# A change to a kernel

A Trainium2 kernel in raw Bass. Each change is traced through the code before it is run; then its result is given, and at the end why.

## The inputs

From the reference program:

~~~python
D_MODEL = 1024
BATCH = 1
SEQ = 2048
DEPTH = 1
CHUNK = 64
Q_BLOCK = 128
N_MIXERS = 3
D_FF = 4 * D_MODEL
EPS = 1e-6
A_HEADS = 8
A_HEAD_DIM = D_MODEL // (2 * A_HEADS)
A_V_DIM = 2 * A_HEAD_DIM
POOL_WINDOWS = (2, 4, 8, 16)
POOL_GROUP = D_MODEL // len(POOL_WINDOWS)
C_HEADS = 8
C_HEAD_DIM = D_MODEL // C_HEADS
C_KV_HEADS = 2
IDX_HEADS = 8
IDX_DIM = 64
TOPK_MAX = 256
C_SPLIT_SIZES = (C_HEADS * C_HEAD_DIM, C_KV_HEADS * C_HEAD_DIM, C_KV_HEADS * C_HEAD_DIM,
                 IDX_HEADS * IDX_DIM, IDX_DIM, IDX_HEADS)
C_IN = sum(C_SPLIT_SIZES)
kernel_name = "hybrid_diffattn_pool_dsa_trunk"
_drawn_inputs = setup_inputs
def setup_inputs(seed: int = 0) -> dict:
    key = jax.random.key(seed)
    ks = jax.random.split(key, 24)
    f32 = jnp.float32
    nA, nB, nC = _n_layers_of(0), _n_layers_of(1), _n_layers_of(2)
    def w(k, shape, fan_in, gain=1.0):
        return jax.random.normal(k, shape, f32) * (gain * fan_in ** -0.5)
    def g(k, shape):
        return 1.0 + 0.02 * jax.random.normal(k, shape, f32)
    def lam(k, shape):
        return 0.1 * jax.random.normal(k, shape, f32)
    return {
        "x": jax.random.normal(ks[0], (BATCH, SEQ, D_MODEL), f32),
        "norm1_g": g(ks[1], (DEPTH, D_MODEL)),
        "norm2_g": g(ks[2], (DEPTH, D_MODEL)),
        "a_w_in": w(ks[3], (nA, D_MODEL, 3 * D_MODEL), D_MODEL),
        "a_q_norm_g": g(ks[4], (nA, A_HEAD_DIM)),
        "a_k_norm_g": g(ks[5], (nA, A_HEAD_DIM)),
        "a_lambda_q1": lam(ks[6], (nA, A_HEAD_DIM)),
        "a_lambda_k1": lam(ks[7], (nA, A_HEAD_DIM)),
        "a_lambda_q2": lam(ks[8], (nA, A_HEAD_DIM)),
        "a_lambda_k2": lam(ks[9], (nA, A_HEAD_DIM)),
        "a_subln_g": g(ks[10], (nA, A_V_DIM)),
        "a_w_out": w(ks[11], (nA, A_HEADS * A_V_DIM, D_MODEL), A_HEADS * A_V_DIM, 0.5),
        "b_w_group": w(ks[12], (nB, len(POOL_WINDOWS), POOL_GROUP, POOL_GROUP), POOL_GROUP),
        "b_scale": g(ks[13], (nB, D_MODEL)),
        "c_w_in": w(ks[14], (nC, D_MODEL, C_IN), D_MODEL),
        "c_q_norm_g": g(ks[15], (nC, C_HEAD_DIM)),
        "c_k_norm_g": g(ks[16], (nC, C_HEAD_DIM)),
        "c_w_out": w(ks[17], (nC, C_HEADS * C_HEAD_DIM, D_MODEL), C_HEADS * C_HEAD_DIM, 0.5),
        "mlp_w1": w(ks[18], (DEPTH, D_MODEL, D_FF), D_MODEL),
        "mlp_w2": w(ks[19], (DEPTH, D_FF, D_MODEL), D_FF, 0.5),
    }
def setup_inputs(seed=0):
    import zlib
    import numpy as np
    out = dict(_drawn_inputs(seed))
    spreads = {}
    factors = {'norm1_g': 3.651,
     'norm2_g': 4.854,
     'a_q_norm_g': 7.743,
     'a_k_norm_g': 6.673,
     'a_lambda_q1': 5.427,
     'a_lambda_k2': 8.0,
     'a_subln_g': 6.43}
    for name, (base, spread) in spreads.items():
        noise = np.random.default_rng([zlib.crc32(name.encode()), seed]).standard_normal(out[name].shape)
        drawn = base * np.exp(spread * noise) if base else spread * noise
        out[name] = __import__('jax').numpy.asarray(drawn.astype(out[name].dtype))
    for name, factor in factors.items():
        out[name] = (out[name] * factor).astype(out[name].dtype)
    return out
~~~

## The kernel

This version passes the check below. Parts that the changes do not touch are left out, as marked.

~~~python
from contextlib import ExitStack
from dataclasses import dataclass
import concourse.bass as bass
from concourse import mybir
F32 = mybir.dt.float32
F32R = mybir.dt.float32r
BF16 = mybir.dt.bfloat16
ACT = mybir.ActivationFunctionType
ALU = mybir.AluOpType
AX = mybir.AxisListType
P = 128
S, D, DFF = 2048, 1024, 4096
H, DH = 8, 64
HD = 2 * DH
NT = S // P
KT = D // P
HALF = KT // 2
BANK = 512
TPB = BANK // P
EPS = 1e-6
SCALE = DH ** -0.5
LAMBDA_INIT = 0.2
MASKED = -1e30
# ... lines 24 to 29 stand in the diff
    return min(BANK, (t + 1) * P - bank * BANK)
def pieces_of(t, m):
    nb = banks_of(t)
    if nb == 1:
        return [(0, 1, 2 * m + t % 2)]
    if nb == 2:
        return [(0, 2, 2 * m)]
    if nb == 3:
        wide, narrow = (2, 0) if t % 2 else (0, 2)
        return [(2, 1, narrow + 1), (0, 2, wide)] if m else [(0, 2, wide), (2, 1, narrow)]
    return [(0, 2, 0), (2, 2, 2)]
def piece_keys(t, first, banks):
# ... lines 42 to 52 left out
def split(a):
    return a // NT, a % NT
def group_count(a, n):
    h, t = split(a)
# ... lines 57 to 59 left out
def piece_count(a, m, k):
    h, t = split(a)
# ... lines 62 to 64 left out
def wide_count(a, m, k):
    h, t = split(a)
    return 2 * (h * WIDE + sum(count_of(i) for i in range(t) if count_of(i) > 1)) + m * count_of(t) + k + 1
def sums_through(a):
    h, t = split(a)
    return h * sum(count_of(i) > 1 for i in range(NT)) + sum(count_of(i) > 1 for i in range(t + 1))
def last_users():
    users, held = {}, {}
    for a in range(H * NT):
        for m in range(2):
            for k, (first, banks, place) in enumerate(pieces_of(a % NT, m)):
                users[a, m, k] = [held[b] for b in range(place, place + banks) if b in held]
                for b in range(place, place + banks):
                    held[b] = (a, m, k)
    return users
LAST_USERS = last_users()
# ... lines 81 to 90 stand in the diff
        o = [("o", t + 1, n) for n in range(2)] if t >= -1 else []
        if j >= BIG:
            order += qk + u + p + o
        else:
            order += p[:1] + p[1:2] + u + p[2:] + qk + o
    order += [("u", NT - OUT0 - 1, n) for n in range(2)]
    order += [("p", H * NT - 1, n) for n in range(banks_of(NT - 1))]
    order += [("o", NT - OUT0 + 1, n) for n in range(2)]
    for t in range(NT - OUT0 + 1, NT):
        order += [("u", t - 1, n) for n in range(2)]
        order += [("o", t + 1, n) for n in range(2)] if t + 1 < NT else []
    return order
# ... lines 103 to 112 left out
def stage_places():
    used, order, places = {}, {}, {}
    for t in range(NT):
# ... lines 116 to 127 left out
        for o in made_with(t):
            place = group[order.get(group, 0) % len(group)]
            order[group] = order.get(group, 0) + 1
# ... lines 131 to 138 left out
def attention_engines(nc, ctx, x, norm1_g, w_in, q_g, k_g, lambdas, w_out, sub_g, norm2_g, o_dram, u_dram,
# ... lines 140 to 144 left out
    u_ring = at("u_ring", [P, US, 2, KT, P], F32R, 0)
# ... lines 146 to 154 left out
    w_hi = at("w_hi", [P, KT, 3 * HD], F32R, 172)
    w_lo = at("w_lo", [P, KT, 3 * HD], F32R, 184)
    w_out_hi = at("w_out_hi", [P, KT, D], F32R, 0)
    w_out_lo = at("w_out_lo", [P, KT, D], F32R, 32)
    w_out_raw = at("w_out_raw", [P, KT, D], F32, 32)
# ... lines 160 to 236 left out
    u_stored = [sem(f"u_stored{n}") for n in range(US)]
    u_loaded = [sem(f"u_loaded{n}") for n in range(US)]
    w_loaded = [sem(f"w_loaded{n}") for n in range(4)]
    w_hi_set, w_lo_set = sem("w_hi_set"), [sem(f"w_lo_set{n}") for n in range(4)]
    proj_half, qkv_kept = sem("proj_half"), sem("qkv_kept")
# ... lines 242 to 258 left out
    w_out_hi_set, w_out_lo_set = sem("w_out_hi_set"), sem("w_out_lo_set")
# ... lines 260 to 270 left out
    w_view = w_in.rearrange("(kt p) (s c) -> p kt s c", p=P, s=3)
    ALL = H * NT
# ... lines 273 to 284 left out
    def act_split_weights(act, hp, pieces):
        for n in pieces:
            if hp:
                act.wait_ge(proj_half, 2 * hp * NT - (1 if n < 2 else 0))
            act.wait_ge(w_loaded[n], (hp + 1) * 48)
            act.activation(w_piece(w_hi, n), raw_piece(n), ACT.Copy).then_inc(w_hi_set, 1)
    def low_weights(engine, hp, n):
        engine.wait_ge(w_hi_set, hp * 4 + n + 1)
        engine.tensor_tensor(w_piece(w_lo, n), raw_piece(n), w_piece(w_hi, n).bitcast(F32), ALU.subtract)\
            .then_inc(w_lo_set[n], 1)
    def pe_project(pe, n, half, quarters=(0, 1)):
        hp, j = split(n)
        if quarters[0] == 0:
            if half == 0 and n:
                pe.wait_ge(qkv_kept, n)
            if j == 0:
                for piece in (2 * half, 2 * half + 1):
                    pe.wait_ge(w_lo_set[piece], hp + 1)
            if hp == 0:
                pe.wait_ge(u_lo_set, n + 1)
            else:
                pe.wait_ge(u_loaded[n % US], 16 * ((n - NT) // US + 1))
        u = u_ring[:, n % US]
        for q in quarters:
            for kt in range(half * HALF + q * 2, half * HALF + q * 2 + 2):
                for part, w in ((0, w_hi), (0, w_lo), (1, w_hi)):
                    last = pe.matmul(proj[:, 0:3 * HD], u[:, part, kt, :], w[:, kt, :],
                                     start=(kt == 0 and part == 0 and w is w_hi),
                                     stop=(kt == KT - 1 and part == 1))
        if quarters[-1] == 1:
            last.then_inc(proj_half, 1)
    def act_keep_qkv(act, n):
        act.wait_ge(proj_half, 2 * n + 2)
# ... lines 318 to 347 left out
    def act_v(act, n):
        hp, j = split(n)
# ... lines 350 to 353 left out
    def low_v(engine, n):
        hp, j = split(n)
# ... lines 356 to 383 left out
    def pe_turn_qk(pe, n):
        slot = slot_of("qk", n)
        pe.wait_ge(qk_normed, n + 1)
        wait_slot(pe, "qk", n)
# ... lines 388 to 393 left out
    def act_turned_qk(act, n):
        hp, j = split(n)
        slot, rows = slot_of("qk", n), slice(j * P, (j + 1) * P)
# ... lines 397 to 401 left out
    def dve_turned_qk(dve, n):
        hp, j = split(n)
        slot, rows, low = slot_of("qk", n), slice(j * P, (j + 1) * P), slice(DH, P)
# ... lines 405 to 411 left out
    def pe_scores(pe, a, m):
        h, t = split(a)
# ... lines 414 to 452 left out
    def act_exp(act, a, m, k):
        t, par = a % NT, a % 2
        if k == 0:
# ... lines 456 to 463 left out
            for tile, plane, place in ((BIG, 0, 8), (BIG, 1, 10), (BIG + 1, 0, 9)):
# ... lines 465 to 513 left out
    def pe_values(pe, a, n):
        h, t = split(a)
        g, nb, tiles = group_count(a, n), banks_of(t), bank_width(t, n) // P
# ... lines 517 to 556 left out
        act.wait_ge(o_rs_set, a + 1)
        act.activation(o_sum[:, par, :], o_sum[:, par, :], ACT.Copy, scale=o_rs[:, par:par + 1])\
           .then_inc(o_normed, 1)
    def store_output(sp, a):
        h, t = split(a)
        sp.wait_ge(o_normed, a + 1)
        sp.dma_start(o_dram[t * P:(t + 1) * P, h * HD:(h + 1) * HD], o_sum[:, a % 2, :])\
          .then_inc(o_stored[a % 2], 16)
    def load_u(sp, n):
        sp.wait_ge(proj_half, 2 * (n - US) + 2)
        if n - NT < US:
            sp.wait_ge(u_stored[n % US], 16 * (NT // US))
# ... lines 569 to 576 stand in the diff
        engine.wait_ge(w_out_hi_set, kt + 1)
        engine.tensor_tensor(w_out_lo[:, kt, :], w_out_raw[:, kt, :], w_out_hi[:, kt, :].bitcast(F32),
                             ALU.subtract).then_inc(w_out_lo_set, 1)
    def o_row(t):
        return p_all[:, 0, 0:D] if t == NT - 1 else o_in
    def load_o(sp, t):
# ... lines 583 to 589 stand in the diff
        else:
            sp.wait_ge(p_turned, groups_through(ALL - 2))
        a = ALL - NT + t if t < NT - 2 else ALL - 2 * NT + t
        cols = slice(0, D if t < NT - 2 else D - HD)
        sp.wait_ge(o_stored[a % 2], 16 * (a // 2 + 1))
# ... lines 595 to 600 stand in the diff
        sp.dma_start(xh[:, t % 2, :], x[t * P:(t + 1) * P, :]).then_inc(xr_loaded[t % 2], 16)
    def store_h(sp, t):
        sp.wait_ge(h_set, 2 * t + 2)
        sp.dma_start(h_dram[t * P:(t + 1) * P, :], xh[:, t % 2, :]).then_inc(h_stored[t % 2], 16)
    def store_u2(sp, t):
        pair = t // 2
        for o in made_with(t):
            sp.wait_ge(u2_lo_set, NP * pair + o + 1)
            factor = u_ops[pair // 4, FACTORS.index(MADE[o])].rearrange("k p i c -> i p k c")
            sp.dma_start(factor[pair % 4], stage(pair, o).bitcast(F32)).then_inc(u2_stored[STAGE[pair, o][0]], 16)
    def pe_turn_o(pe, t):
        if t == NT - 1:
# ... lines 613 to 615 left out
        for n in range(2):
            wait_slot(pe, "o", t, n)
            for c in range(HALF):
                kt = n * HALF + c
                rows = o_row(t)[:, kt * P:(kt + 1) * P]
                if t >= NT - 2 and kt == KT - 1:
# ... lines 622 to 630 left out
            act.activation(ot_hi[:, t % 2, n * BANK:(n + 1) * BANK], turn[:, slot_of("o", t, n), :], ACT.Copy,
                           scale=g_o[:, :]).then_inc(ot_hi_set, 1)
    def dve_turned_o(dve, t):
        for n in range(2):
            dve.wait_ge(ot_hi_set, 2 * t + n + 1)
            cols = slice(n * BANK, (n + 1) * BANK)
            dve.scalar_tensor_tensor(ot_lo[:, t % 2, cols], turn[:, slot_of("o", t, n), :], g_o[:, :],
                                     ot_hi[:, t % 2, cols].bitcast(F32), ALU.mult, ALU.subtract)\
               .then_inc(ot_lo_set, 1)
    def product_bank(t, d):
        return proj if t <= NT - OUT0 else scores[:, 2 * (t % 2) + d, :]
    def pe_product(pe, t, d, parts=(0, 1)):
# ... lines 643 to 649 stand in the diff
                pe.wait_ge(h_set, 2 * t + d)
            elif t <= NT - OUT0 + 2:
                pe.wait_ge(exp_done, scores_through(ALL - 1))
            else:
                pe.wait_ge(h_set, 2 * (t - 2) + d + 1)
# ... lines 655 to 660 stand in the diff
                                     stop=(kt == KT - 1 and o is ot_lo))
        if parts[-1] == 1:
            last.then_inc(multiplied, 1)
    def dve_residual(dve, t, d):
        part = xh[:, t % 2, d * BANK:(d + 1) * BANK]
        dve.wait_ge(multiplied, 2 * t + d + 1)
        dve.wait_ge(xr_loaded[t % 2], 16 * (t // 2 + 1))
        dve.tensor_tensor(part, product_bank(t, d)[:, 0:BANK], part, ALU.add).then_inc(h_set, 1)
    def act_square_h(act, t):
        act.wait_ge(h_set, 2 * t + 2)
        if t:
# ... lines 672 to 693 left out
    def pe_turn_u2(pe, t):
# ... lines 695 to 697 left out
        for n in range(2):
            if t < NT - 1:
                wait_slot(pe, "u", t, n)
            for c in range(HALF):
                kt = n * HALF + c
                last = pe.transpose(u2_bank(t, n)[:, c * P:(c + 1) * P], u2_nat[:, kt * P:(kt + 1) * P],
# ... lines 704 to 799 left out
    def sync(sp):
# ... lines 801 to 804 left out
        load_lambdas(sp)
        def store_u(j):
            sp.wait_ge(u_lo_set, j + 1)
            sp.dma_start(u_dram[j], u_ring[:, j % US].rearrange("p a k r -> p (a k r)").bitcast(F32))\
              .then_inc(u_stored[j % US], 16)
        for j in range(2, NT):
            sp.wait_ge(u_normed, j - 1)
            sp.dma_start(x_in[:, j % 2, :], x[j * P:(j + 1) * P, :]).then_inc(x_loaded[j % 2], 16)
            if j == 2:
                load_gains(sp)
            if BIG <= j < BIG + 4:
# ... lines 816 to 830 stand in the diff
                    sp.wait_ge(scored, scores_through(a - 1))
                else:
                    sp.wait_ge(pv_done, groups_through(a - 2))
                for kt in range(j * HALF, (j + 1) * HALF):
                    sp.dma_start(w_out_raw[:, kt, :], w_out[kt * P:(kt + 1) * P, :])\
                      .then_inc(w_out_loaded[j], 16)
            t = output_tile(h, j)
            if t >= 1:
                store_h(sp, t - 1)
            if t >= -1:
                load_o(sp, t + 1)
# ... lines 842 to 847 left out
        for t in range(NT - OUT0, NT):
# ... lines 849 to 859 left out
            if t == NT - 3:
# ... lines 861 to 863 left out
                for n in range(3):
                    mlp.load_u(sp, 0, n)
            if t == NT - 2:
                for place in (0, 2, 4, 6):
                    sp.wait_ge(u2_stored[place], 16 * STAGED[place])
                for n in range(3, 5):
                    mlp.load_u(sp, 0, n)
# ... lines 871 to 873 left out
        for n in range(5, NP):
            mlp.load_u(sp, 0, n)
        for par in range(2):
            sp.wait_ge(o_stored[par], 16 * (ALL // 2 - 1))
    def gpsimd(pool):
# ... lines 879 to 884 left out
        def x_factor(j):
            pool.wait_ge(x_squared, j + 1)
            pool.tensor_tensor(x_var[:, j % 2:j % 2 + 1], x_ss[:, j % 2:j % 2 + 1], eps[:, :], ALU.add)\
                .then_inc(x_var_set, 1)
            pool.wait_ge(x_var_set, j + 1)
            if j >= 2:
                pool.wait_ge(u_normed, j - 1)
            pool.tensor_tensor(x_rs[:, j % 2:j % 2 + 1], x_var[:, j % 2:j % 2 + 1],
                               minus_half[:, 0:1], ALU.pow).then_inc(x_rs_set, 1)
        pool.wait_ge(ident_set, 4)
        x_factor(0)
# ... lines 896 to 907 stand in the diff
            h, j = split(a)
# ... lines 909 to 943 stand in the diff
            pool_factor_h(pool, t)
            if t >= NT - 3:
                mlp.low_first_w1(pool, t - NT + 3)
        pool_factor_h(pool, NT - 1)
    def scalar(act):
        def x_square(j):
            act.wait_ge(x_loaded[j % 2], 16 * (j // 2 + 1))
            if j >= 1:
                act.wait_ge(x_squared, j)
            if j >= 2:
                act.wait_ge(x_var_set, j - 1)
            act.activation(x_junk, x_in[:, j % 2, :], ACT.Square, scale=D ** -0.5,
                           accum_out=x_ss[:, j % 2:j % 2 + 1]).then_inc(x_squared, 1)
        def high_u(j):
            act.wait_ge(u_turned, j + 1)
            if j >= US:
                act.wait_ge(proj_half, 2 * (j - US) + 2)
                act.wait_ge(u_stored[j % US], 16 * (j // US))
            act.activation(u_ring[:, j % US, 0].rearrange("p k r -> p (k r)"),
                           flat[:, (j % 2) * D:(j % 2 + 1) * D], ACT.Copy).then_inc(u_hi_set, 1)
        load_weights(act, 0, (2, 3))
        x_square(0)
        x_square(1)
        act_split_weights(act, 0, (0, 1))
# ... lines 968 to 990 stand in the diff
            act_turned_p(act, a - 1, 0)
            act_exp(act, a, 1, 0)
            act_square_output(act, a - 2)
            for g in range(1, nb):
                act_turned_p(act, a - 1, g)
            act_norm_output(act, a - 2)
            act_output_low(act, a - 1)
            act_square_output(act, a - 1)
            if n < ALL:
                act_keep_qkv(act, n)
                act_square_qk(act, n)
# ... lines 1002 to 1010 stand in the diff
            act_exp(act, a, 0, 0)
            if a:
                act_turned_p(act, a - 1, 0)
# ... lines 1014 to 1021 stand in the diff
                act_sums_u2(act, t - 1)
            if n < ALL:
                act_keep_qkv(act, n)
                act_square_qk(act, n)
                act_v(act, n)
            if n - 1 < ALL:
                act_turned_qk(act, n - 1)
# ... lines 1029 to 1037 stand in the diff
                act_square_h(act, t)
        def big_step(a, n, nb):
            h, j = split(a)
            t = output_tile(h, j)
            np = count_of(j)
            if j > BIG:
                act_output_low(act, a - 2)
            for k in range(np):
                act_exp(act, a, 0, k)
            if n - 1 < ALL:
                act_turned_qk(act, n - 1)
            if j > BIG:
# ... lines 1050 to 1057 stand in the diff
            act_exp(act, a, 1, 0)
            if n < ALL:
                act_keep_qkv(act, n)
            if nb > 2:
                act_turned_p(act, a - 1, 2)
            act_exp(act, a, 1, 1)
            if nb > 3:
                act_turned_p(act, a - 1, 3)
            if n < ALL:
                act_square_qk(act, n)
                act_v(act, n)
            act_norm_output(act, a - 2)
            if t >= 0:
# ... lines 1071 to 1088 stand in the diff
        act_turned_u2(act, t - 1)
        for g in range(4):
            act_turned_p(act, ALL - 1, g)
        act_norm_output(act, ALL - 2)
        act_sums_u2(act, t - 1)
        act_turned_o(act, t + 1)
        act_output_low(act, ALL - 1)
        act_square_output(act, ALL - 1)
        act_square_h(act, t)
        act_norm_output(act, ALL - 1)
        for t in range(NT - OUT0 + 1, NT):
            act_turned_u2(act, t - 1)
# ... lines 1101 to 1106 left out
    def vector(dve):
        def u_norm(j):
            dve.wait_ge(x_rs_set, j + 1)
            if j >= 2:
                dve.wait_ge(u_turned, j - 1)
            dve.scalar_tensor_tensor(u_nat[:, j % 2, :], x_in[:, j % 2, :], x_rs[:, j % 2:j % 2 + 1],
                                     g1_row, ALU.mult, ALU.mult).then_inc(u_normed, 1)
        def low_u(j):
            dve.wait_ge(u_hi_set, j + 1)
            dve.tensor_tensor(u_ring[:, j % US, 1].rearrange("p k r -> p (k r)"),
                              flat[:, (j % 2) * D:(j % 2 + 1) * D],
                              u_ring[:, j % US, 0].rearrange("p k r -> p (k r)").bitcast(F32),
                              ALU.subtract).then_inc(u_lo_set, 1)
# ... lines 1120 to 1129 left out
            dve.tensor_scalar(neg_lam[:, :], lam_d[:, :], LAMBDA_INIT, None, ALU.subtract)\
               .then_inc(lam_step, 1)
        dve.memset(qk_sq[:, :, DH:DH + 1], EPS).then_inc(eps_set, 1)
        dve.wait_ge(g1_loaded, 16)
        u_norm(0)
        u_norm(1)
        low_weights(dve, 0, 1)
        low_u(0)
        low_weights(dve, 0, 2)
        low_weights(dve, 0, 3)
        dve.memset(mask_l[:, :], 0.0).then_inc(consts_set, 1)
        dve.memset(mask_r[:, :], 0.0).then_inc(consts_set, 1)
# ... lines 1142 to 1161 stand in the diff
            dve_max(dve, a, 0, 0)
            dve_max(dve, a, 1, 0)
            dve_turned_p(dve, a - 1, 0)
            dve_output(dve, a - 2)
            for g in range(1, nb):
                dve_turned_p(dve, a - 1, g)
            dve_combine(dve, a)
            dve_output(dve, a - 1)
            if n < ALL:
                dve_sum_qk(dve, n)
# ... lines 1172 to 1178 stand in the diff
                dve_turned_p(dve, a - 1, g)
            if t >= 0:
                dve_residual(dve, t, 0)
            if t >= 1:
                dve_turned_u2(dve, t - 1)
            dve_combine(dve, a)
            if t >= 0:
# ... lines 1186 to 1191 stand in the diff
                dve_turned_qk(dve, n - 1)
            if a:
                dve_output(dve, a - 1)
            if t >= -1:
                dve_turned_o(dve, t + 1)
            if t >= 0:
                dve_norm_u2(dve, t)
        def big_step(a, n, nb):
            h, j = split(a)
            t = output_tile(h, j)
            for k in range(2):
                dve_max(dve, a, 0, k)
            if j > BIG:
                dve_output(dve, a - 2)
                dve_combine(dve, a - 1)
            if t >= 0:
                dve_residual(dve, t, 0)
            if t >= 1:
                dve_turned_u2(dve, t - 1)
            dve_max(dve, a, 1, 0)
            if n - 1 < ALL:
                dve_turned_qk(dve, n - 1)
            dve_turned_p(dve, a - 1, 0)
            dve_max(dve, a, 1, 1)
            if nb > 1:
                dve_turned_p(dve, a - 1, 1)
            if t >= 0:
                dve_residual(dve, t, 1)
            for g in range(2, nb):
                dve_turned_p(dve, a - 1, g)
            if t >= 0:
                dve_turned_o(dve, t + 1)
            if t >= 1:
                dve_sums_u2(dve, t - 1)
            if n < ALL:
                dve_sum_qk(dve, n)
            if t >= 0:
                dve_norm_u2(dve, t)
# ... lines 1230 to 1240 stand in the diff
        dve_residual(dve, t, 0)
        dve_turned_u2(dve, t - 1)
        for n in range(4):
            dve_turned_p(dve, ALL - 1, n)
        dve_sums_u2(dve, t - 1)
        dve_residual(dve, t, 1)
        dve_turned_o(dve, t + 1)
        dve_output(dve, ALL - 1)
        dve_norm_u2(dve, t)
        for t in range(NT - OUT0 + 1, NT):
            dve_residual(dve, t, 0)
            dve_turned_u2(dve, t - 1)
            if t + 1 < NT:
                dve_turned_o(dve, t + 1)
            dve_sums_u2(dve, t - 1)
            dve_residual(dve, t, 1)
            dve_norm_u2(dve, t)
    def tensor(pe):
        def turn_u(j):
            pe.wait_ge(u_normed, j + 1)
            if j >= 2:
                pe.wait_ge(u_lo_set, j - 1)
            for kt in range(KT):
                last = pe.transpose(scores[:, 2 * (j % 2) + kt // TPB, (kt % TPB) * P:(kt % TPB + 1) * P],
                                    u_nat[:, j % 2, kt * P:(kt + 1) * P], ident[:, :])
# ... lines 1266 to 1278 stand in the diff
            return range(nb - (2 if nb == TPB else 1), nb)
        def first_step(a, n, nb):
            pe_scores(pe, a, 0)
            pe_scores(pe, a, 1)
            for g in late_values(a - 2):
                pe_values(pe, a - 2, g)
            if n < ALL:
                pe_project(pe, n, 0)
            pe_turn_p(pe, a - 1, 0)
            pe_turn_p(pe, a - 1, 1)
            pe_values(pe, a - 1, 0)
            pe_turn_p(pe, a - 1, 2)
            pe_values(pe, a - 1, 1)
            if n < ALL:
                pe_project(pe, n, 1, (0,))
            pe_turn_p(pe, a - 1, 3)
            pe_values(pe, a - 1, 2)
            if n < ALL:
                pe_project(pe, n, 1, (1,))
            pe_values(pe, a - 1, 3)
            if n - 1 < ALL:
# ... lines 1300 to 1316 stand in the diff
            if t >= 0:
                pe_product(pe, t, 1)
            if n - 1 < ALL:
                pe_turn_qk(pe, n - 1)
            for g in range(nb):
                pe_values(pe, a - 1, g)
            if t >= -1:
                pe_turn_o(pe, t + 1)
        def big_step(a, n, nb):
            h, j = split(a)
            t = output_tile(h, j)
            pe_scores(pe, a, 0)
            if j > BIG:
                for g in late_values(a - 2):
                    pe_values(pe, a - 2, g)
            if n < ALL:
                pe_project(pe, n, 0)
            if n - 1 < ALL:
                pe_turn_qk(pe, n - 1)
            if t >= 0:
                pe_product(pe, t, 0)
                pe_turn_u2(pe, t - 1)
            pe_scores(pe, a, 1)
            if t >= 0:
                pe_product(pe, t, 1, (0,))
            pe_turn_p(pe, a - 1, 0)
            if n < ALL:
                pe_project(pe, n, 1, (0,))
            if nb > 1:
                pe_turn_p(pe, a - 1, 1)
            if n < ALL:
                pe_project(pe, n, 1, (1,))
            if t >= 0:
                pe_product(pe, t, 1, (1,))
            for g in range(late_values(a - 1)[0]):
                pe_values(pe, a - 1, g)
                if g + 2 < nb:
                    pe_turn_p(pe, a - 1, g + 2)
            if t >= 0:
                pe_turn_o(pe, t + 1)
# ... lines 1357 to 1367 stand in the diff
        t = NT - OUT0
        pe_product(pe, t, 0)
        pe_turn_u2(pe, t - 1)
        pe_turn_p(pe, last, 0)
        pe_turn_p(pe, last, 1)
        pe_product(pe, t, 1, (0,))
        pe_values(pe, last, 0)
        pe_turn_p(pe, last, 2)
        pe_values(pe, last, 1)
        pe_turn_p(pe, last, 3)
        pe_product(pe, t, 1, (1,))
        pe_values(pe, last, 2)
# ... lines 1380 to 1433 left out
class Mlp:
# ... lines 1435 to 1447 left out
    def w1_quarter(self, i, cols):
        return self.w1.rearrange("(kt p) f -> p kt f", p=P)[:, i * HALF:(i + 1) * HALF, cols]
# ... lines 1450 to 1452 left out
    def load_u(self, sp, chunk, n):
        sp.dma_start(self.u[n % NP].rearrange("p i a k r -> p (i a k r)").bitcast(F32),
                     self.u_ops[chunk, n // 2, n % 2].rearrange("p i c -> p (i c)"))\
          .then_inc(self.u_loaded[n % NP], 16)
# ... lines 1457 to 1467 left out
def mlp_engines(nc, ctx, h_dram, w1, w2, out, at, banks, mlp, last_tile):
# ... lines 1469 to 1552 left out
    def sync(sp):
# ... lines 1554 to 1572 left out
        def loads(b, it, chunk, first):
# ... lines 1574 to 1578 left out
            if not static(it, 0):
# ... lines 1580 to 1582 left out
                for n in range(NP):
                    sp.wait_ge(u_used, it * 2 * NP - NP + n + 1)
                    mlp.load_u(sp, chunk, n)
# ... lines 1586 to 1596 left out
            for n in range(NP, 2 * NP):
                sp.wait_ge(u_used, it * 2 * NP + n - NP + 1)
                mlp.load_u(sp, chunk, n)
# ... lines 1600 to 1813 left out
    def tensor(pe):
        def up(it, p):
            pe.wait_ge(w1_lo_set, it * NP + p + 1)
            if p == 0 and static(it, 0):
                pe.wait_ge(last_tile.o_summed, H * NT)
# ... lines 1819 to 1929 left out
~~~

## The check

Each version is built for the chip and then run in the instruction-level simulator with its race detector on. The run must end, and the outputs must be finite and agree with the reference within bounds. A version can fail by a data race, a semaphore race, a deadlock, NaN or inf, wrong values, a read of memory that it has not written, or a refusal by the build. The simulator fills memory that was never written with NaN and refuses most reads of bytes that still belong to an earlier tile.

## Change 1, to the kernel above

~~~diff
--- before.py
+++ after.py
@@ -24,6 +24,9 @@
 US = 4
 BIG = 8
 OUT0 = 4
+LEAD = 12
+SPLIT_AT = NT - LEAD - 1
+TURNED_WITH = ((1,), (2,), (3,), (4, 5), (6,), (7,), (8, 9), (10,), (11,), (12,), (13,), (14,), (15,))
 def banks_of(t):
     return t // TPB + 1
 def bank_width(t, bank):
@@ -81,10 +84,10 @@
 def output_tile(h, j):
     return j - OUT0 if h == H - 1 else -2
 def turn_order():
-    order = [("qk", n) for n in range(NT - 1)]
+    order = [("qk", n) for n in range(LEAD - 1)]
     for a in range(H * NT):
         h, j = split(a)
-        qk = [("qk", a + NT - 1)] if a + NT - 1 < H * NT else []
+        qk = [("qk", a + LEAD - 1)] if a + LEAD - 1 < H * NT else []
         p = [("p", a - 1, n) for n in range(banks_of((a - 1) % NT))] if a else []
         t = output_tile(h, j)
         u = [("u", t - 1, n) for n in range(2)] if t >= 1 else []
@@ -569,8 +572,7 @@
         sp.dma_start(u_ring[:, n % US].rearrange("p a k r -> p (a k r)").bitcast(F32), u_dram[n % NT])\
           .then_inc(u_loaded[n % US], 16)
     def high_w_out(act, kt):
-        if kt == 0:
-            act.wait_ge(proj_half, 2 * ALL)
+        act.wait_ge(proj_half, 2 * (ALL - US + kt // 2 + 1))
         act.wait_ge(w_out_loaded[kt // HALF], 16 * HALF)
         act.activation(w_out_hi[:, kt, :], w_out_raw[:, kt, :], ACT.Copy).then_inc(w_out_hi_set, 1)
     def low_w_out(engine, kt):
@@ -583,7 +585,6 @@
         if t == 0:
             for n in range(4):
                 sp.wait_ge(w_lo_set[n], H)
-            sp.wait_ge(proj_half, 2 * ALL)
             sp.dma_start(g2_row[:, :], norm2_g.to_broadcast([P, D])).then_inc(g2_loaded, 16)
         elif t < NT - 1:
             sp.wait_ge(o_turned, 2 * t)
@@ -595,6 +596,8 @@
         sp.dma_start(o_row(t)[:, cols], o_dram[t * P:(t + 1) * P, cols])\
           .then_inc(o_last_loaded if t == NT - 1 else o_loaded, 16)
     def load_x(sp, t):
+        if t == 0:
+            sp.wait_ge(proj_half, 2 * ALL)
         if t >= 2:
             sp.wait_ge(h_stored[t % 2], 16 * (t // 2))
             sp.wait_ge(u2_normed, t - 1)
@@ -643,7 +646,6 @@
         if parts[0] == 0:
             if d == 0:
                 pe.wait_ge(ot_lo_set, 2 * t + 2)
-                pe.wait_ge(w_out_lo_set, KT)
             if t == 0 and d == 0:
                 pe.wait_ge(qkv_kept, ALL)
             elif t <= NT - OUT0:
@@ -655,6 +657,8 @@
         cols = slice(d * BANK, (d + 1) * BANK)
         for part in parts:
             for kt in range(part * HALF, part * HALF + HALF):
+                if t == 0 and d == 0:
+                    pe.wait_ge(w_out_lo_set, kt + 1)
                 for o, w in ((ot_hi, w_out_hi), (ot_hi, w_out_lo), (ot_lo, w_out_hi)):
                     last = pe.matmul(product_bank(t, d)[:, 0:BANK], o[:, t % 2, kt * P:(kt + 1) * P], w[:, kt, cols],
                                      start=(kt == 0 and o is ot_hi and w is w_out_hi),
@@ -816,15 +820,12 @@
                 load_weights(sp, 1, (j - BIG,))
             store_u(j - 2)
         store_u(NT - 2)
-        load_u(sp, NT)
         store_u(NT - 1)
-        for n in range(NT + 1, NT + 3):
-            load_u(sp, n)
         for a in range(ALL):
             h, j = split(a)
-            if a + NT + 3 < ALL:
-                load_u(sp, a + NT + 3)
-            if j == 4 and h + 2 < H:
+            if NT <= a + LEAD + 3 < ALL:
+                load_u(sp, a + LEAD + 3)
+            if j == SPLIT_AT + 3 and h + 2 < H:
                 load_weights(sp, h + 2, range(4))
             if h == H - 1 and j < 2:
                 if j == 0:
@@ -896,12 +897,11 @@
         x_factor(1)
         low_weights(pool, 0, 0)
         x_factor(2)
-        for j in range(NT):
-            if j == NT - 1:
-                low_weights(pool, 1, 0)
+        for j in range(LEAD):
             pool_factor_qk(pool, j)
-            if j + 3 < NT:
-                x_factor(j + 3)
+            for t in TURNED_WITH[j]:
+                if t + 2 < NT:
+                    x_factor(t + 2)
             pool_norm_qk(pool, j)
             low_v(pool, j)
         def small_step(a, n):
@@ -909,35 +909,36 @@
             if j == 0 and a:
                 pool_output(pool, a - 2)
                 pool_output(pool, a - 1)
+            splits = j == SPLIT_AT and h + 1 < H
+            if splits:
+                low_weights(pool, h + 1, 0)
             if n < ALL:
                 pool_factor_qk(pool, n)
                 pool_norm_qk(pool, n)
                 low_v(pool, n)
+            if splits:
+                low_weights(pool, h + 1, 2)
             if j:
                 pool_output(pool, a - 1)
-            if h == H - 1 and j <= 3:
-                low_w_out(pool, 2 * j)
-                low_w_out(pool, 2 * j + 1)
+            if splits:
+                low_weights(pool, h + 1, 3)
+            if h == H - 1 and 1 <= j <= US:
+                low_w_out(pool, 2 * j - 2)
+                low_w_out(pool, 2 * j - 1)
             if output_tile(h, j) >= 0:
                 pool_factor_h(pool, output_tile(h, j))
         def big_step(a, n):
             h, j = split(a)
             if j > BIG:
                 pool_output(pool, a - 2)
-            if j == NT - 1 and h + 2 < H:
-                low_weights(pool, h + 2, 0)
-                low_weights(pool, h + 2, 1)
             if n < ALL:
                 pool_factor_qk(pool, n)
                 pool_norm_qk(pool, n)
                 low_v(pool, n)
-            if j == NT - 1 and h + 2 < H:
-                low_weights(pool, h + 2, 2)
-                low_weights(pool, h + 2, 3)
             if output_tile(h, j) >= 0:
                 pool_factor_h(pool, output_tile(h, j))
         for a in range(ALL):
-            (big_step if a % NT >= BIG else small_step)(a, a + NT)
+            (big_step if a % NT >= BIG else small_step)(a, a + LEAD)
         pool_output(pool, ALL - 2)
         pool_output(pool, ALL - 1)
         for t in range(NT - OUT0, NT - 1):
@@ -968,23 +969,21 @@
         high_u(0)
         act_split_weights(act, 0, (2, 3))
         act.wait_ge(eps_set, 1)
-        for j in range(NT):
-            if j + 2 < NT:
-                x_square(j + 2)
-            if j + 1 < NT:
-                high_u(j + 1)
+        for j in range(LEAD):
+            for t in TURNED_WITH[j]:
+                if t + 1 < NT:
+                    x_square(t + 1)
+                high_u(t)
             if j == 0:
                 act.wait_ge(lam_step, 1)
                 act.activation(lam_e[:, :], lam_s[:, :], ACT.Exp).then_inc(lam_step, 1)
                 act.activation(g_o[:, :], g_o_raw[:, :], ACT.Copy, scale=1.0 - LAMBDA_INIT)
-            if j == NT - 1:
-                act_split_weights(act, 1, (0, 1))
             act_keep_qkv(act, j)
             act_square_qk(act, j)
             act_v(act, j)
             if j:
                 act_turned_qk(act, j - 1)
-        act_split_weights(act, 1, (2, 3))
+        high_u(NT - 1)
         def first_step(a, n, nb):
             act_output_low(act, a - 2)
             act_exp(act, a, 0, 0)
@@ -1002,9 +1001,6 @@
                 act_v(act, n)
             if n - 1 < ALL:
                 act_turned_qk(act, n - 1)
-            if n >= ALL:
-                high_w_out(act, 0)
-                high_w_out(act, 1)
         def small_step(a, n, nb):
             h, j = split(a)
             t = output_tile(h, j)
@@ -1014,8 +1010,13 @@
             act_exp(act, a, 1, 0)
             for g in range(1, nb):
                 act_turned_p(act, a - 1, g)
+            if h == H - 1 and j == US:
+                high_w_out(act, KT - 2)
+                high_w_out(act, KT - 1)
             if t >= 1:
                 act_turned_u2(act, t - 1)
+            if j == SPLIT_AT and h + 1 < H:
+                act_split_weights(act, h + 1, (0, 1))
             if a >= 2:
                 act_norm_output(act, a - 2)
             if t >= 1:
@@ -1029,9 +1030,11 @@
             if a:
                 act_output_low(act, a - 1)
                 act_square_output(act, a - 1)
-            if h == H - 1 and 1 <= j <= 3:
-                high_w_out(act, 2 * j)
-                high_w_out(act, 2 * j + 1)
+            if j == SPLIT_AT and h + 1 < H:
+                act_split_weights(act, h + 1, (2, 3))
+            if h == H - 1 and 1 <= j < US:
+                high_w_out(act, 2 * j - 2)
+                high_w_out(act, 2 * j - 1)
             if t >= -1:
                 act_turned_o(act, t + 1)
             if t >= 0:
@@ -1050,8 +1053,6 @@
                 act_square_output(act, a - 2)
             if t >= 1:
                 act_turned_u2(act, t - 1)
-            if j == NT - 1 and h + 2 < H:
-                act_split_weights(act, h + 2, (0, 1))
             act_turned_p(act, a - 1, 0)
             if nb > 1:
                 act_turned_p(act, a - 1, 1)
@@ -1071,18 +1072,16 @@
                 act_turned_o(act, t + 1)
             if t >= 1:
                 act_sums_u2(act, t - 1)
-            if j == NT - 1 and h + 2 < H:
-                act_split_weights(act, h + 2, (2, 3))
             if t >= 0:
                 act_square_h(act, t)
         for a in range(ALL):
             nb = banks_of((a - 1) % NT) if a else 0
             if a % NT >= BIG:
-                big_step(a, a + NT, nb)
+                big_step(a, a + LEAD, nb)
             elif a and a % NT == 0:
-                first_step(a, a + NT, nb)
+                first_step(a, a + LEAD, nb)
             else:
-                small_step(a, a + NT, nb)
+                small_step(a, a + LEAD, nb)
         act_output_low(act, ALL - 2)
         act_square_output(act, ALL - 2)
         t = NT - OUT0
@@ -1142,20 +1141,17 @@
         dve.wait_ge(consts_set, 2)
         dve.memset(mask_l[0:1, 0:DH], 1.0).then_inc(consts_set, 1)
         dve.memset(mask_r[0:1, :], MASKED).then_inc(consts_set, 1)
-        for j in range(NT):
-            if j + 2 < NT:
-                u_norm(j + 2)
-            if j + 1 < NT:
-                low_u(j + 1)
+        for j in range(LEAD):
+            for t in TURNED_WITH[j]:
+                if t + 1 < NT:
+                    u_norm(t + 1)
+                low_u(t)
             if j == 0:
                 lambdas_and_gains()
-            if j == NT - 1:
-                low_weights(dve, 1, 1)
             dve_sum_qk(dve, j)
             if j:
                 dve_turned_qk(dve, j - 1)
-        low_weights(dve, 1, 2)
-        low_weights(dve, 1, 3)
+        low_u(NT - 1)
         dve.wait_ge(lam_step, 4)
         def first_step(a, n, nb):
             dve_combine(dve, a - 1)
@@ -1172,7 +1168,8 @@
             if n - 1 < ALL:
                 dve_turned_qk(dve, n - 1)
         def small_step(a, n, nb):
-            t = output_tile(*split(a))
+            h, j = split(a)
+            t = output_tile(h, j)
             dve_max(dve, a, 0, 0)
             dve_max(dve, a, 1, 0)
             for g in range(nb):
@@ -1186,6 +1183,8 @@
                 dve_residual(dve, t, 1)
             if t >= 1:
                 dve_sums_u2(dve, t - 1)
+            if j == SPLIT_AT and h + 1 < H:
+                low_weights(dve, h + 1, 1)
             if n < ALL:
                 dve_sum_qk(dve, n)
             if n - 1 < ALL:
@@ -1230,11 +1229,11 @@
         for a in range(ALL):
             nb = banks_of((a - 1) % NT) if a else 0
             if a % NT >= BIG:
-                big_step(a, a + NT, nb)
+                big_step(a, a + LEAD, nb)
             elif a and a % NT == 0:
-                first_step(a, a + NT, nb)
+                first_step(a, a + LEAD, nb)
             else:
-                small_step(a, a + NT, nb)
+                small_step(a, a + LEAD, nb)
         dve_output(dve, ALL - 2)
         dve_combine(dve, ALL - 1)
         t = NT - OUT0
@@ -1266,13 +1265,14 @@
             last.then_inc(u_turned, 1)
         pe.wait_ge(ident_set, 4)
         turn_u(0)
-        for j in range(NT):
-            if j + 1 < NT:
-                turn_u(j + 1)
+        for j in range(LEAD):
+            for t in TURNED_WITH[j]:
+                turn_u(t)
             pe_project(pe, j, 0)
             pe_project(pe, j, 1)
             if j:
                 pe_turn_qk(pe, j - 1)
+        turn_u(NT - 1)
         pe.wait_ge(consts_set, 4)
         def late_values(a):
             nb = banks_of(a % NT)
@@ -1300,17 +1300,20 @@
                 pe_turn_qk(pe, n - 1)
         def small_step(a, n, nb):
             t = output_tile(*split(a))
+            if a == 0:
+                pe_project(pe, n, 0)
+                pe_project(pe, n, 1)
             pe_scores(pe, a, 0)
             pe_scores(pe, a, 1)
             if a:
                 pe_turn_p(pe, a - 1, 0)
-            if n < ALL:
+            if a and n < ALL:
                 pe_project(pe, n, 0)
             if t >= 0:
                 pe_product(pe, t, 0)
             if nb > 1:
                 pe_turn_p(pe, a - 1, 1)
-            if n < ALL:
+            if a and n < ALL:
                 pe_project(pe, n, 1)
             if t >= 1:
                 pe_turn_u2(pe, t - 1)
@@ -1357,11 +1360,11 @@
         for a in range(ALL):
             nb = banks_of((a - 1) % NT) if a else 0
             if a % NT >= BIG:
-                big_step(a, a + NT, nb)
+                big_step(a, a + LEAD, nb)
             elif a and a % NT == 0:
-                first_step(a, a + NT, nb)
+                first_step(a, a + LEAD, nb)
             else:
-                small_step(a, a + NT, nb)
+                small_step(a, a + LEAD, nb)
         last = ALL - 1
         for g in late_values(last - 1):
             pe_values(pe, last - 1, g)
~~~

### Trace

1. The hunks, in order.
- Constants: LEAD=12, SPLIT_AT=3, and TURNED_WITH with 13 entries. Entries 0..11 hold 1, 2, 3, (4,5), 6, 7, (8,9), 10, 11, 12, 13, 14.
- turn_order: qk turns 0..10 come first, then a+11 in each step.
- high_w_out: proj_half wait per kt. load_o loses a proj_half wait; load_x(0) gains it.
- pe_product: w_out_lo_set wait per kt at t=0, d=0.
- sync: load_u(a+15) from n=16; load_weights(h+2) at j=6.
- gpsimd: prologue over 12 tiles with x_factor(t+2); weight lows 0, 2, 3 at j=3; w_out lows at j=1..4.
- scalar: prologue x_square(t+1), high_u(t); weight splits at j=3; w_out highs at j=1..4.
- vector: prologue u_norm(t+1), low_u(t); low piece 1 at j=3.
- tensor: prologue turn_u(t), then turn_u(15); at a=0 the projection moves ahead of the scores.
- All main loops use n=a+12.

2. Coverage of the prologue. turn_u covers 0, 1..14 and 15. high_u and low_u cover the same tiles. x_square covers 0, 1, then 2..15. u_norm covers 0, 1, then 2..15. x_factor covers 0, 1, 2, then 3..15, the last from t=13 at j=10. Nothing is missing or doubled.

3. u_ring reuse. `act.wait_ge(proj_half, 2 * (j - US) + 2)` makes high_u(5) at j=3 need projection 1, high_u(9) at j=6 need projection 5, high_u(14) at j=11 need projection 10, and high_u(15) need projection 11. Each was issued on PE in an earlier trip, and its qkv_kept wait is met by an earlier act_keep_qkv. No cycle comes from the ring.

4. Weight splitting at j=3, h=0: n=15. Pieces 0 and 1 wait for proj_half 31, the first half of projection 15; pieces 2 and 3 wait for 32. PE issues both halves in step a=3. Projection 16 at a=4 waits for w_lo_set[piece] >= 2. The ACT order 0, 1, 2, 3 agrees with `engine.wait_ge(w_hi_set, hp * 4 + n + 1)`. The next raw load is at j=6, after these lows; its wait line is left out.

5. load_u and w_out. a=1 issues load_u(16), which waits for proj_half 26 (projection 12, issued at a=0) and u_stored 64. The last load is n=127 at a=112. w_out_hi covers bytes 0..32 KiB, exactly u_ring: 4 KiB per kt, 8 KiB per slot. The wait for projection 124+kt//2 frees slot kt//2. For kt=7 that is 256 = 2*ALL, reached at a=115. ACT issues kt 6 and 7 at j=4, after it. This holds.

6. Does the double entry (4,5) keep the RMS chain in step? Factors first. GpSimd before the loop makes x_factor 0, 1, 2. Trip j=0 adds 3 (t=1), j=1 adds 4, j=2 adds 5. So x_rs_set is 6 on entering j=3. Trip j=3 on GpSimd is `pool_factor_qk(pool, j)` for 3, and only then x_factor(6) for t=4 and x_factor(7) for t=5.

7. The Vector engine in trip j=3 runs u_norm(5), low_u(4), u_norm(6), low_u(5), and after these `dve_sum_qk(dve, j)` for 3. u_norm(5) waits for x_rs_set >= 6, which is met. u_norm(6) executes `dve.wait_ge(x_rs_set, j + 1)`, that is 7. The seventh increment comes only from x_factor(6).

8. Can GpSimd reach x_factor(6)? It stands behind pool_factor_qk(3). The body of that helper is left out. The visible data flow is act_square_qk(n) into qk_sq, with `dve.memset(qk_sq[:, :, DH:DH + 1], EPS)` putting the epsilon into the summed row, then dve_sum_qk(n), then the factor, then pool_norm_qk(n). A factor for tile 3 must take tile 3's sum. That sum is behind u_norm(6) on the in-order Vector queue. The cycle is: Vector u_norm(6) needs GpSimd x_factor(6), which is behind pool_factor_qk(3), which needs Vector dve_sum_qk(3), which is behind u_norm(6).

9. Was the earlier order free of this? Before, trip j had u_norm(j+2) on Vector, while x_factor(j+2) was made in GpSimd trip j-1. At j=3 that was u_norm(5) with x_factor(5) from trip 2. In the new code a single entry whose t is one above the preceding entry keeps that distance: u_norm(t+1) uses the factor made with t-1, one trip earlier. The second member of a pair has t-1 in its own trip, so the factor falls after pool_factor_qk of the same trip. The pair (8,9) at j=6 has the same shape: u_norm(10) needs x_factor(10), made with t=8 in trip 6.

10. Could another increment help? x_rs_set is raised only in the printed x_factor. ACT supplies x_square(6) at t=5 of trip 3, so x_factor(6) lacks no input; it lacks only its turn. PE stops at turn_u(5) or later, for `pe.wait_ge(u_normed, j + 1)` at turn_u(6) is never met. ACT then blocks too. No outside agent breaks the cycle.

11. A second place: bank release before the first scores. Formerly pe_project(15) waited for u_lo_set 16 before any scores. Now turn_u(15) waits for 14 and projection 12 waits for 13, while low_u(14) and low_u(15) still read banks 0..3 through flat. pe_scores(0, 0) writes bank 0 and pe_scores(0, 1) bank 2. The printed lines contain no wait for u_lo_set 15 or 16 on that path. The start of pe_scores is left out, so this stays open as a possible PSUM race. It lies after trip 3 in any case.

12. Turn order. The prologue turns 0..10, step a turns a+11, placed in small steps after p and u and in big steps first, as the PE code does. Closed by `qk = [("qk", a + LEAD - 1)]`.

13. Weighing. The cycle of steps 6 to 10 is met in prologue trip 3 on every schedule, before the open point of step 11 can be reached. It rests on one hidden dependency, the factor of tile 3 on its own sum, which the data flow all but fixes. The forecast is a deadlock, with GpSimd stopped in pool_factor_qk(3) and Vector stopped in u_norm(6).

Verdict before the run: it deadlocks (chance of passing: 7 in 100).

### Result

The version deadlocked.

~~~text
DeadlockException: Deadlock detected!
simulate(): machine quiescent with 5 timeline(s) still parked — deadlock:
  Core 0: PL waits for DVE, DVE waits for PL.
  The program has branches, so an instruction said to be still to come may never run.
  Core 0: PL is stuck at I-1493 (EventSemaphore, just before kernel.py:340): qk_var_set (Sem149) is 3 and must be >= 4. DVE I-9296 (TensorReduce, kernel.py:335) would add 1, but comes 4 instructions after I-9290, where DVE is stuck; 124 more instructions would add to it.
  Core 0: DVE is stuck at I-9290 (EventSemaphore, just before kernel.py:1111): x_rs_set (Sem124) is 6 and must be >= 7. PL I-1499 (TensorTensor, kernel.py:893) would add 1, but comes 4 instructions after I-1493, where PL is stuck; 9 more instructions would add to it.
  Core 0: PE is stuck at I-14756 (EventSemaphore, just before kernel.py:1263): u_normed (Sem125) is 6 and must be >= 7. DVE I-9291 (TensorScalarPtr, kernel.py:1111) would add 1, but comes 1 instruction after I-9290, where DVE is stuck; 9 more instructions would add to it.
  Core 0: ACT is stuck at I-3605 (EventSemaphore, just before kernel.py:963): u_turned (Sem126) is 6 and must be >= 7. PE I-14764 (Matmult, kernel.py:1263) would add 1, but comes 8 instructions after I-14756, where PE is stuck; 9 more instructions would add to it.
  Core 0: SP is stuck at I-137 (DMACopy, kernel.py:812): u_lo_set (Sem128) is 5 and must be >= 6. DVE I-9293 (TensorTensor, kernel.py:1115) would add 1, but comes 2 instructions after I-9290, where DVE is stuck; 10 more instructions would add to it.
~~~

## Trying a fix

Steps 6 to 10: PL holds qk_var_set 3 of 4, DVE x_rs_set 6 of 7. x_factor(6) and x_factor(10) must precede their trips' qk factors. Likely same slip: low_w_out(7) behind pool_output(a - 1) at j=4. Step 11's banks need u_lo_set 16 before scores.

~~~diff
--- before.py
+++ after.py
@@ -899,8 +899,9 @@
         x_factor(2)
         for j in range(LEAD):
+            for t in TURNED_WITH[j][1:]:
+                x_factor(t + 1)
             pool_factor_qk(pool, j)
-            for t in TURNED_WITH[j]:
-                if t + 2 < NT:
-                    x_factor(t + 2)
+            if TURNED_WITH[j][-1] + 2 < NT:
+                x_factor(TURNED_WITH[j][-1] + 2)
             pool_norm_qk(pool, j)
             low_v(pool, j)
@@ -919,11 +920,11 @@
             if splits:
                 low_weights(pool, h + 1, 2)
+            if h == H - 1 and 1 <= j <= US:
+                low_w_out(pool, 2 * j - 2)
+                low_w_out(pool, 2 * j - 1)
             if j:
                 pool_output(pool, a - 1)
             if splits:
                 low_weights(pool, h + 1, 3)
-            if h == H - 1 and 1 <= j <= US:
-                low_w_out(pool, 2 * j - 2)
-                low_w_out(pool, 2 * j - 1)
             if output_tile(h, j) >= 0:
                 pool_factor_h(pool, output_tile(h, j))
@@ -1304,4 +1305,5 @@
                 pe_project(pe, n, 0)
                 pe_project(pe, n, 1)
+                pe.wait_ge(u_lo_set, NT)
             pe_scores(pe, a, 0)
             pe_scores(pe, a, 1)
~~~

Factors 3 to 15 are still made once and in order; x_square(6) and x_square(10) depend on nothing behind the moved factors. The w_out lows need only highs that ACT reaches without pool_output(a - 1). low_u(15) needs no PE work behind the new wait, so it adds no cycle. The remaining risk is a race over storage in left-out lines, such as o_in or g2_row, where the proj_half wait moved. A pass is more likely than not. Chance of passing: 73 in 100.

The patched version passed the check.

The pass confirms that the cycle of trip 3 is gone; the patched version was not run on a chip. The first hunk cures it. The other two rest on left-out lines and no run tested them alone. "Step 11's banks need u_lo_set 16" is stated too firmly: the step left that open. If `pe_scores` does not already protect its banks, `pe_scores(pe, 0, 0)`, which writes bank 0, needs only `u_lo_set` 15, because `low_u(15)` reads banks 2 and 3; the added wait holds it for 16. Moving `low_w_out` only at `j == US` would change less.

## Why change 1 failed

The deciding rule is that each queue executes its waits in order. The Trainium skill's page "PSUM — Partial Sum Buffer" calls the ScalarE, VectorE and GpSimdE queues strict FIFO. Before the change, `u_norm(j + 2)` used a factor made in trip j-1, so no `u_norm` waited for a factor that Pool makes only after the `pool_factor_qk` of the same trip. A chip would hang too (not run): neither semaphore can rise.

The trace in hindsight. The forecast was right. Steps 6 to 8 decided it, and they hold. Step 8 guessed the left-out body of `pool_factor_qk`; the message confirms it through `qk_var_set`. Step 5 closed the `w_out` move on `proj_half` and the ACT order alone. What it says of the loads and of the ring's bytes holds, but it did not trace where Pool issues `low_w_out` for kt 6 and 7 against `pe_product`. At j=4 of the last head Pool has them behind `pool_output(pool, a - 1)`, while PE has `pe_values(pe, a - 1, g)` behind `pe_product(pe, t, 0)`, which waits for `w_out_lo_set` up to 8. If `pool_output` needs those values (its body is left out), that is a second cycle. The failing run ended before that point, and the patched version moves the lows ahead, so neither run shows it. The doubt of step 11 also stays open: the patched version passed with the added wait for `u_lo_set`, and that does not show whether the start of `pe_scores`, which is left out, already protects the banks.

To carry over. When a software-pipelined prologue is given uneven trips, recount for each doubled trip how far every producer queue runs ahead. Check that the second item's input is not queued behind a helper that waits for the same trip's later work on the consumer.
